# A change to a kernel

A Trainium2 kernel in raw Bass for eight cores. Each change is traced through the code before it is run; then its result is given, and at the end why.

## The inputs

From the reference program:

~~~python
D_MODEL = 1024
BATCH = 8
SEQ = 2048
DEPTH = 1
D_MIX = D_MODEL
CONV_DIM = D_MIX // 2
CONV_KSIZE = 3
SB_HEADS = 8
SB_HEAD_DIM = 64
SB_DIM = SB_HEADS * SB_HEAD_DIM
Q_BLOCK = 128
D_FF = 4 * D_MODEL
N_MOD = 6
EPS = 1e-6
IN_SPLITS = (CONV_DIM, 2 * CONV_DIM, 3 * CONV_DIM,
             3 * CONV_DIM + SB_DIM, 3 * CONV_DIM + 2 * SB_DIM)
D_IN = 3 * CONV_DIM + 3 * SB_DIM
def setup_inputs(seed: int = 0) -> dict:
    key = jax.random.key(seed)
    ks = jax.random.split(key, 20)
    f32 = jnp.float32
    nrm = lambda k, shape, s: jax.random.normal(k, shape, f32) * s
    return {
        "x": nrm(ks[0], (BATCH, SEQ, D_MODEL), 1.0),
        "c": nrm(ks[1], (BATCH, D_MODEL), 1.0),
        "w_ada": nrm(ks[2], (D_MODEL, N_MOD * D_MODEL), D_MODEL ** -0.5),
        "b_ada": nrm(ks[3], (N_MOD * D_MODEL,), 0.01),
        "norm1_g": 1.0 + nrm(ks[4], (D_MODEL,), 0.02),
        "w_in": nrm(ks[5], (D_MODEL, D_IN), D_MODEL ** -0.5),
        "conv_w": nrm(ks[6], (CONV_KSIZE, CONV_DIM), CONV_KSIZE ** -0.5),
        "q_norm_g": 1.0 + nrm(ks[7], (SB_HEAD_DIM,), 0.02),
        "k_norm_g": 1.0 + nrm(ks[8], (SB_HEAD_DIM,), 0.02),
        "conv_out_g": 1.0 + nrm(ks[9], (CONV_DIM,), 0.02),
        "attn_out_g": 1.0 + nrm(ks[10], (SB_DIM,), 0.02),
        "w_out": nrm(ks[11], (D_MIX, D_MODEL), D_MIX ** -0.5),
        "norm2_g": 1.0 + nrm(ks[12], (D_MODEL,), 0.02),
        "w_ff1": nrm(ks[13], (D_MODEL, D_FF), D_MODEL ** -0.5),
        "w_ff2": nrm(ks[14], (D_FF, D_MODEL), D_FF ** -0.5),
    }
~~~

## The kernel

This version passes the check below. Parts that the changes do not touch are left out, as marked.

~~~python
import numpy as np
import ml_dtypes
import concourse.bass as bass
import concourse.mybir as mybir
from contextlib import ExitStack
from concourse.bass_utils import run_bass_kernel_spmd
F32 = mybir.dt.float32
BF16 = mybir.dt.bfloat16
AF = mybir.ActivationFunctionType
ALU = mybir.AluOpType
S = 2048
D = 1024
DIN = 3072
DFF = 4096
EPS = 1e-6
KB = 1024
NV = 96
V_C, V_BADA, V_G1, V_G2, V_CONV, V_GQ, V_GK, V_GMIX = 0, 8, 56, 64, 72, 84, 85, 86
C_ID, C_TRI, C_COMP, C_BLK, C_ONES, C_NEGM = 0, 128, 256, 384, 512, 640
SM_MODT = 0
SM_A1, SM_S1, SM_A2, SM_S2 = 48, 56, 64, 72
SM_SC32 = 80
SM_SS1, SM_RS1, SM_SS2, SM_RS2 = 88, 104, 120, 136
SM_SSM, SM_RSM = 152, 184
SM_HALO = 216
SM_C64, SM_EPS = 224, 225
NTT = 4
UNITS = []
# ... lines 29 to 32 left out
NU = len(UNITS)
COMPS = [sum(1 for u in UNITS[:n] if u[2] > 0) for n in range(NU + 1)]
LASTU = [n for n, u in enumerate(UNITS) if u[2] == 0]
def qlo_of(n):
    i, c, kb = UNITS[n]
    return max(0, kb - 4 * i) * 128
FSTEPS = [(0, 0), (1, 0), (2, 0), (3, 0)] + [(q, t) for q in (3, 0, 1, 2) for t in (1, 2, 3)]
HALVES = ("Q", "V", "C", "F1", "F2")
ADA_HEAD = (2, 0, 3, 1)
ADA_MID = (6, 7, 8, 9, 4, 5, 11, 10)
GATE = (4, 5, 10, 11)
TURN1 = ()
TURN2 = (1, 2, 3)
def on_act(task):
    k = task[0]
    if k == "T":
        return task[1] == 0 and (task[2] > 3 or task[2] % 2 == 0)
    if k == "N":
        return task[1] > 0 and task[2] % 2 == 0
    if k == "F1":
        return task[1] >= 4
    return False
def apart(task):
    return task[0] == "Q" and task[1] == 0 and task[2] < 7
def group(task):
    return task[:-1] if task[0] in HALVES else task
def filler():
    conv = lambda t: [("C", t, j, p, h) for j in range(4) for p in range(3) for h in range(2)]
    norm = lambda t: [("T", t, kc) for kc in range(8)] if t not in TURN1 else []
    qk = lambda t, m: [("Q", t, m, 0), ("Q", t, m, 1), ("Q", t, 4 + m, 0), ("Q", t, 4 + m, 1)]
    val = lambda t, m: [("V", t, m, 0), ("V", t, m, 1)]
    out = lambda t: [("O", t, tbi, fh, p) for tbi in range(4) for fh in range(2) for p in range(2)]
    norm2 = lambda t: [("N", t, kc) for kc in range(8)] if t not in TURN2 else []
    f1 = lambda s: [("F1", s, ffc, h) for ffc in range(8) for h in range(2)]
    f2 = lambda s: [("F2", s, tbi, fh, h) for tbi in range(4) for fh in range(2) for h in range(2)]
    def weave(a, b, n):
        return [x for i in range(max(len(a), len(b)) // n + 1) for x in a[i * n:i * n + n] + b[i * n:i * n + n]]
    q = norm(0) + [("A", ci) for ci in ADA_HEAD]
    q += [("Q", 0, m, h) for h in range(2) for m in range(7)] + [("Q", 0, 7, h) for h in range(2)]
    for m in (3, 2, 1, 0):
        q += val(0, m)
    q += norm(1)
    qkv = lambda t: [x for m in range(4) for x in qk(t, m) + val(t, m)]
    q += weave(qkv(1), conv(0)[:12], 6) + conv(0)[12:] + [("A", 6)] + norm(2) + [("A", 7)]
    q += weave(qkv(2), conv(1)[:12], 6) + conv(1)[12:] + [("A", 8), ("A", 9)] + norm(3)
    q3 = weave(qkv(3), conv(2)[:6], 6)
    q += q3[:20] + [("A", 4)] + q3[20:] + [("A", 5)] + conv(2)[6:] + [("A", 11)] + conv(3)[:CUT] + out(0) + conv(3)[CUT:] + [("A", 10)] + norm2(0)
    for s in range(4):
        q += f1(s) + f2(s)
    q += out(1) + out(2) + norm2(1) + out(3) + f1(4) + norm2(2) + f2(4) + f1(5) + norm2(3)
    q += f2(5) + f1(6)
    for s in range(7, 16):
        q += f1(s) + f2(s - 1)
    q += f2(15)
    return q
MM = 0.2155
DMA_RATE = 0.34
DMA_LATER = 0.25
TAIL = {"PA": 0.163 + 0.152, "PD": 0.163 + 0.106, "PP": 0.0, "AP": 0.1 + 0.144, "AD": 0.1 + 0.102, "AA": 0.1 + 0.2, "DP": 0.085 + 0.146, "DA": 0.085 + 0.146, "DD": 0.085 + 0.105,
        "PM": 0.3, "AM": 0.3, "DM": 0.2, "MP": 0.0, "MA": 0.0, "MD": 0.0, "MM": 0.0}
SWITCH = {("f", "v"): 0.094, ("v", "s"): 0.121, ("s", "f"): 0.104, ("v", "f"): 0.104, ("f", "s"): 0.1, ("s", "v"): 0.1}
def modes(t):
    if t[0] != "PB":
        return "ff"
    n = t[1]
    first = "v" if avs_of(n) else "s"
    if n >= NU:
        return first + "v"
    return first + ("f" if UNITS[n][2] >= 4 * UNITS[n][0] and not MASK else "s")
def took(e, t):
# ... lines 103 to 130 left out
        return 0.26
    if k == "VY":
        return 0.6
    if k == "VS":
        return 0.345
    if k == "C":
        return (0.6, 0.68, 1.2)[t[3]]
    if k == "CT":
        return (0.39, 0.73, 0.66)[t[3]]
    if k == "F1":
        return 0.61 if on_act(t) else 1.41
    if k == "A":
        return 0.61 if t[1] in GATE else (0.4 if t[1] < 2 else 0.09)
    return {"X": 1.14, "XN": 0.665, "T": 0.455, "TM": 0.25, "QB": 0.665, "V": 0.6, "SC": 0.08, "SA": 0.08, "AF": 0.3, "W": 1.2, "O": 0.67, "NS": 1.15, "NN": 0.67,
            "N": 0.455, "F2": 1.41}[k]
PAIR = True
NA = 3
MASK = False
FIRST8 = ("V", 0, 0, 1)
LATE1 = None
LATE2 = 0
QFIRST = 2
ALIAS = False
def avs_of(n):
    if not PAIR:
        return [n - 3] if 3 <= n < NU + 3 else []
    return [u for u in (n - 4, n - 3) if 0 <= u < NU] if n % 2 == 0 else []
def pb_of(u):
    return next(n for n in range(u + 3, u + 5) if u in avs_of(n))
PB_END = max(pb_of(u) for u in range(NU)) + 1
def held_for(t):
    k = t[0]
    if k == "C" and t[3] == 2:
        return 0.7
    if k in ("F1", "F2"):
        return 0.7
    return None
def evictor(g):
    k = g[0]
    if k == "Q":
        return "D", ("QB",) + g[1:]
    if k == "QB" or on_act(g):
        return "A", g
    return "D", g
HOLD = 0.0
AGE_A, AGE_D, AGE_S = 0, 0.5, 16
LOOK = 25
CUT = 24
def plan():
    q = filler()
    U = lambda i, c, kb: UNITS.index((i, c, kb))
    ops, first = {}, {}
    def op(e, t, *pre):
        ops[(e, t)] = [x for x in pre if x is not None]
    Q = ("Q", "V", "C")
# ... lines 186 to 191 left out
    tile_ops = lambda t, kinds: [("P", x) for x in q if x[0] in kinds and x[1] == t and x[-1] == 1]
    for x in q:
# ... lines 194 to 253 left out
                    op("D", ("NS", t, tbi), ("D", x), *tile_ops(2, Q), ("P", ("C", 3, 3, 0, 1)))
# ... lines 255 to 261 left out
        if k == "F1":
# ... lines 263 to 266 left out
            else:
# ... lines 268 to 270 left out
                ops[("P", x)] += [("A" if on_act(("N", t, kc)) else "D", ("N", t, kc)) for kc in range(4, 8)]
                if on_act(g):
                    op("A", g, ("P", x), ("D", f1[n - 2]), ("M", ("out", 0)), ("A", f1[n - 1]) if on_act(f1[n - 1]) else None)
                op("D", g, ("A", g) if on_act(g) else ("P", x), ("P", ("F2", s - 2, 3, 1, 1)) if s >= 2 else None, ("D", f1[n - 1]) if n else None)
        if k == "F2":
            s, tbi, fh, h = x[1:]
            if h == 0:
                op("P", x, ("M", ("w2", s if s < 4 else -1, FSTEPS[s][0])), *[("D", ("F1", s, f)) for f in range(8)])
            else:
                op("D", x[:-1], ("P", x), ("D", ("A", 10)), ("D", ("A", 11)))
    for t in TURN1:
        for kc in range(8):
            op("D", ("TM", t, kc), *[("M", ("turn1", t, b)) for b in range(4)])
    for t in TURN2:
        for kc in range(8):
            op("A" if on_act(("N", t, kc)) else "D", ("N", t, kc), *[("M", ("turn2", t, b)) for b in range(4)])
    for t in range(4):
        for b in range(4):
            op("D" if t else "A", ("X", t, b), ("M", ("x", t, b)), (("M", ("turn1", t - 1, b)) if t - 1 in TURN1 else ("P", ("T", t - 1, 7))) if t else None)
            op("D", ("XN", t, b), ("A", ("XR", t, b // 2)))
        for p in range(2):
            op("A", ("XR", t, p), ("D" if t else "A", ("X", t, 2 * p)), ("D" if t else "A", ("X", t, 2 * p + 1)))
        op("A", ("RS", t), ("D", ("SC", t, 3)), ("D", ("SA", t, 3)))
        for p in range(2):
            op("A", ("NR", t, p), *[("A" if t else "D", ("NS", t, b)) for b in (2 * p, 2 * p + 1)])
        for b in range(4):
            op("D", ("NN", t, b), ("A", ("NR", t, b // 2)), (("M", ("turn2", t - 1, b)) if t - 1 in TURN2 else ("P", ("N", t - 1, 7))) if t else None, ("M", ("out", 0)) if t else None)
    op("D", ("AF",), *[("D", ("A", c)) for c in (6, 7, 8, 9)])
    for kc in range(8):
        op("D", ("W", kc), ("M", ("wo", kc)), ("D", ("A", 4)), ("D", ("A", 5)), *tile_ops(3, ("Q",)))
    for n, (i, c, kb) in enumerate(UNITS):
        op("P", ("PA", n), ("A", ("AL", n)), ("A", ("AR", n - 1)) if n else None, ("P", ("PA", n - 1)) if n else None)
        op("P", ("PB", n), ("A", ("AU", n - 1)) if n else None, ("D", ("QB", i, c)), ("D", ("QB", i, 4 + c)), ("P", ("PB", n - 1)) if n else None)
        op("A", ("AU", n), ("P", ("PB", n)), ("D", ("VA", n - 4)) if n >= 4 else None)
        if MASK and kb >= 4 * i:
            op("D", ("VM", n), ("A", ("AU", n)))
        op("A", ("AL", n), ("A", ("AU", n)) if not MASK or kb < 4 * i else ("D", ("VM", n)), ("P", ("PA", n - 2)) if n >= 3 else None)
        op("A", ("AR", n), ("P", ("PA", n)), ("D", ("VA", n - 2)) if n >= 2 else None)
        op("D", ("VA", n), ("A", ("AR", n)), ("P", ("PB", pb_of(n - NA))) if n >= NA else None)
        if kb == 0:
# ... lines 311 to 326 left out
    def move(queue, name, mb, *pre):
        op("M", name, *pre)
        dma[queue].append((name, mb))
# ... lines 330 to 338 left out
            move("S", ("turn1", t, b), 0.0, ("D", ("XN", t, b)), *tile_ops(t - 2, Q))
# ... lines 340 to 343 left out
        move("S", ("wo", kc), 0.5, ("D", ("W", kc - 4)) if kc >= 4 else None, *(tile_ops(3, ("V",)) if kc < 4 else []))
    move("S", ("g2b",), 0.5, ("D", ("QB", 3, 7)))
    move("S", ("x1", 0), 2.0, ("D", ("W", 7)), *tile_ops(2, Q))
# ... lines 347 to 382 left out
    after, left = {}, {}
# ... lines 384 to 396 left out
    user, bank, free = {}, {}, {}
    group_open = [None]
    mode = ["f"]
    seq = [0]
    def done(o, at):
        fin[o] = at
        for s in after.get(o, []):
            left[s] -= 1
            if left[s] == 0:
                admit(s)
    def admit(o):
        ready[o] = max([fin[p] + TAIL[p[0] + o[0]] for p in ops[o]] + [0.0])
        if o[0] in open_:
            open_[o[0]].append(o)
# ... lines 411 to 417 left out
    def banks():
        if ("P", FIRST8) not in fin:
            return range(8)
        out = [5, 6, 7]
        if ("A", ("AU", NU - 1)) in fin:
            out = [0, 1] + out
        if ("A", ("AR", NU - 1)) in fin:
            out = [2, 3] + out
        if ("D", ("VY", 15)) in fin:
            out = [4] + out
        return sorted(out)
    INF = 1e9
# ... lines 430 to 482 left out
        def key(o):
            x = o[1]
            if x[0] in att:
                return (ready[o] - (AGE_A if e == "A" else AGE_D), att[x[0]], x[1])
            if x[0] in ("Q", "QB", "QE"):
                return (ready[o] - QFIRST, 4, 0)
            if x[0] in slow and e == "D" and (x[0] != "XN" or x[1] != 1):
                return (ready[o] + AGE_S, 9, 0)
            return (ready[o], 5, 0)
# ... lines 492 to 567 left out
ORDER, BANK, FREE = plan()
def count():
    fill, aev, vev = {}, {}, {}
    nf = na = nv = 0
    for x in ORDER["P"]:
        if x[0] in ("PA", "PB") or x[0] in HALVES and x[-1] == 0:
            continue
        nf += 1
        fill[group(x)] = nf
    for x in ORDER["A"]:
        if x[0] in ("AU", "AL", "AR"):
            continue
        na += 2 if x[0] in ("XR", "RS", "NR") else 1
        aev[x] = na
    for x in ORDER["D"]:
        k = x[0]
        if k in ("VA", "VY", "VS"):
            continue
        if k == "C":
            nv += (1, 2, 2)[x[3]]
        elif k == "CT":
            nv += (1, 2, 1)[x[3]]
        elif k == "F1":
            nv += 1 if on_act(x) else 2
        else:
            nv += 2 if k in ("AF", "F2") else 1
        vev[x] = nv
    return fill, aev, vev
FILL, AEV, VEV = count()
ARENA = 207872
A_AT = [94, 96, 199]
EARLY = {group(x) for x in ORDER["P"][:ORDER["P"].index(("PB", 0))] if x[0] != "PA" and BANK[group(x)] < 5}
assert all(BANK[group(x)] > 4 for x in ORDER["P"][ORDER["P"].index(("PB", 0)):ORDER["P"].index(("PB", NU - 1))] if x[0] not in ("PA", "PB"))
def build(nc):
    di = lambda n, s, d: nc.dram_tensor(n, s, d, kind="ExternalInput").ap()
    x_d = di("x", [S, D], F32)
    vecs_d = di("vecs", [128, NV], F32)
    cbf_d = di("cbf", [128, 768], BF16)
    bada_d = di("b_ada", [6 * D], F32)
    wada_d = di("w_ada", [12 * 128, 4096], F32)
    win_d = di("w_in", [6 * 128, 4096], F32)
    wout_d = di("w_out", [D, D], F32)
    wff1_d = di("w_ff1", [8 * 128, 4096], F32)
    wff2_d = di("w_ff2", [8 * 128, 4096], F32)
    out_d = nc.dram_tensor("out", [S, D], F32, kind="ExternalOutput").ap()
    es = ExitStack()
    sb = lambda n, s, d: es.enter_context(nc.sbuf_tensor(n, s, d))
    sem = lambda n: es.enter_context(nc.semaphore(n))
    AR = sb("arena", [128, ARENA // 2], BF16)
# ... lines 617 to 621 left out
    PS = [es.enter_context(nc.psum_tensor("ps%d" % i, [128, 1024], F32)) for i in range(4)]
    def bank(b):
        return PS[b // 2][:, (b % 2) * 512:(b % 2) * 512 + 512]
    def bank_bf(b):
        return PS[b // 2][:, (b % 2) * 512:(b % 2) * 512 + 256].bitcast(BF16)
    def pair(k):
        return PS[k][:].rearrange("p (a b) -> p a b", b=512)
    def view(kb, shape, dt):
        off = int(kb * KB)
        n = 1
        for d_ in shape[1:]:
            n *= d_
        a = AR[:, off // 2:(off + n * (4 if dt == F32 else 2)) // 2]
        if dt == F32:
            a = a.bitcast(F32)
        if len(shape) == 3:
            a = a.rearrange("p (a b) -> p a b", b=shape[2])
        return a
    sm = lambda o, n=1: small[:, o:o + n]
    ident = cbf[:, C_ID:C_ID + 128]
    TRI = cbf[:, C_TRI:C_TRI + 128]
    COMP = cbf[:, C_COMP:C_COMP + 128]
    BLK = cbf[:, C_BLK:C_BLK + 128]
    ONES = cbf[:, C_ONES:C_ONES + 128]
    NEGM = cbf[:, C_NEGM:C_NEGM + 128]
# ... lines 647 to 655 left out
    WIN_AT = {3: 106, 4: 114, 5: 122, 1: 130, 2: 138, 0: 146}
    win = [view(WIN_AT[f], [128, 8, 512], BF16) for f in range(6)]
    hT = [view(154 + 8 * i, [128, 8, 512], BF16) for i in range(2)]
    xn = view(170, [128, 4, D], BF16)
# ... lines 660 to 668 left out
    XS_AT = [[40, 44, 48, 52], [56, 60, 64, 68], [48, 52, 64, 68], [48, 52, 64, 68]]
    xs = [[view(o, [128, D], F32) for o in row] for row in XS_AT]
# ... lines 671 to 673 left out
    gate2_b = view(194, [128, D], F32)
    RING_AT = [122, 186, 130, 138, 40, 48, 56, 64]
    ring = [view(o, [128, 4, 1024], BF16) for o in RING_AT]
    X1_AT = [[170, 174, 154, 158], [0, 4, 8, 12], [16, 20, 24, 28], [72, 76, 80, 84]]
    x1 = [[view(o, [128, D], F32) for o in row] for row in X1_AT]
# ... lines 679 to 682 left out
    gT = [view(o, [128, 8, 512], BF16) for o in (178, 146)]
    tmpf = view(201, [128, 512], F32)
    r32 = [view(o, [128, 512], F32) for o in (154, 156)]
    ZP, BP, OB = pair(0), pair(1), 4
    ld_cbf, ld_vecs, ld_g1b, ld_g2b, st_out, st_out0 = [sem(n) for n in ("ld_cbf", "ld_vecs", "ld_g1b", "ld_g2b", "st_out", "st_out0")]
    ld_wah = [sem("ld_wah%d" % i) for i in range(4)]
    ld_wa = sem("ld_wa")
    ld_xs = [[sem("ld_xs%d_%d" % (t, b)) for b in range(4)] for t in range(4)]
# ... lines 691 to 698 left out
    p_fill, a_ev, v_ev = [sem(n) for n in ("p_fill", "a_ev", "v_ev")]
# ... lines 700 to 705 left out
    HEAD_V = max(VEV[evictor(g)[1]] for g in EARLY if evictor(g)[0] == "D")
    HEAD_A = max(AEV[evictor(g)[1]] for g in EARLY if evictor(g)[0] == "A")
    spot = {x: n for n, x in enumerate(ORDER["D"])}
    assert max(spot[g] for g in QBS) == spot[QBS[-1]] == spot[("QB", 3, 7)]
    assert [x for x in ORDER["A"] if x[0] == "QB"] == QBS and [x for x in ORDER["D"] if x[0] == "QB"] == QBS
    assert [x for x in ORDER["A"] if x[0] == "Q"] == [("Q",) + g[1:] for g in QBS]
    def ring_of(s):
        if s < 4:
            return 0, s + 1
        return {3: (0, 4), 0: (4, 1), 1: (0, 5), 2: (4, 2)}[FSTEPS[s][0]]
    @block.sync
    def _(sp):
        for b in range(2):
            sp.dma_start(out=xs[0][b], in_=x_d[b * 128:(b + 1) * 128, :]).then_inc(ld_xs[0][b], 16)
        sp.dma_start(out=vecs[:], in_=vecs_d).then_inc(ld_vecs, 16)
        for b in range(2, 4):
            sp.dma_start(out=xs[0][b], in_=x_d[b * 128:(b + 1) * 128, :]).then_inc(ld_xs[0][b], 16)
        sp.dma_start(out=cbf[:], in_=cbf_d).then_inc(ld_cbf, 16)
        for t in (2, 3):
            for b in range(4):
                tb = 4 * t + b
                sp.wait_ge(v_ev, VEV[("XN", 2, b)] if t == 3 else max(VEV[("XN", t1, b1)] for t1 in range(2) for b1 in range(4)))
                sp.dma_start(out=xs[t][b], in_=x_d[tb * 128:(tb + 1) * 128, :]).then_inc(ld_xs[t][b], 16)
        for t in TURN1:
            sp.wait_ge(p_fill, last_of(("Q", "V", "C"), (t - 2,)))
            for b in range(4):
                sp.wait_ge(v_ev, VEV[("XN", t, b)])
                sp.dma_start(out=hT[t % 2][:, :, b * 128:(b + 1) * 128], in_=xn[:, b, :], transpose=True).then_inc(ld_turn1[t][b], 16)
        if 3 in TURN1:
            for b in range(4):
# ... lines 736 to 738 left out
        sp.dma_start(out=g1b, in_=bada_d[2 * D:3 * D].partition_broadcast(128)).then_inc(ld_g1b, 16)
        sp.dma_start(out=wo32[0], in_=wout_d[0:128, :]).then_inc(ld_wo[0], 16)
        sp.wait_ge(v_ev, max(VEV[("XN", 3, b)] for b in range(4)))
        sp.dma_start(out=wo32[1], in_=wout_d[128:256, :]).then_inc(ld_wo[1], 16)
# ... lines 743 to 748 left out
        sp.wait_ge(v_ev, VEV[("QB", 3, 7)])
        sp.dma_start(out=gate2_b, in_=bada_d[5 * D:6 * D].partition_broadcast(128)).then_inc(ld_g2b, 16)
        sp.wait_ge(v_ev, VEV[("W", 7)])
        sp.wait_ge(p_fill, last_of(("Q", "V", "C"), (2,)))
        for b in range(4):
            sp.dma_start(out=x1[0][b], in_=x_d[b * 128:(b + 1) * 128, :]).then_inc(ld_x1[0], 16)
        for t in range(1, 4):
            if t == 1:
# ... lines 757 to 759 left out
                sp.wait_ge(ld_ring[1], 16 * 4)
            if t == 3:
                sp.wait_ge(v_a, NU)
            sp.dma_start(out=x1_all[t], in_=x_d[t * 512:(t + 1) * 512, :].rearrange("(b p) n -> p b n", p=128)).then_inc(ld_x1[t], 16)
        for tbi in range(4):
            sp.wait_ge(v_ev, VEV[("F2", 3, tbi, 1)])
            sp.dma_start(out=out_d[tbi * 128:(tbi + 1) * 128, :], in_=x1[0][tbi]).then_inc(st_out0, 16)
        for t in TURN2:
            sp.wait_ge(p_o, NU)
            for b in range(4):
                sp.wait_ge(v_ev, VEV[("NN", t, b)])
                sp.dma_start(out=h2T[t][:, :, b * 128:(b + 1) * 128], in_=xn2[t][:, b, :], transpose=True).then_inc(ld_turn2[t][b], 16)
        for t in range(1, 4):
            for tbi in range(4):
                if (t, tbi) == (3, 3):
                    break
                sp.wait_ge(v_ev, VEV[("F2", 12 + t, tbi, 1)])
                sp.dma_start(out=out_d[t * 512 + tbi * 128:t * 512 + (tbi + 1) * 128, :], in_=x1[t][tbi]).then_inc(st_out, 16)
        for fh in range(2):
            sp.wait_ge(v_ev, VEV[("F2", 15, 3, fh)])
            sp.dma_start(out=out_d[S - 128:S, fh * 512:fh * 512 + 512], in_=x1[3][3][:, fh * 512:fh * 512 + 512]).then_inc(st_out, 16)
        sp.wait_ge(st_out0, 16 * 4)
        sp.wait_ge(st_out, 16 * 13)
    @block.gpsimd
    def _(pool):
        flat = lambda v: v.rearrange("p a b -> p (a b)")
        def ada_src(ci):
            return wada_d[ci * 128:(ci + 1) * 128, :]
        def win_load(f):
            pool.dma_start(out=flat(win[f]), in_=win_d[f * 128:(f + 1) * 128, :]).then_inc(ld_win[f], 16)
        def win_half(f, h, landed):
            pool.dma_start(out=flat(win[f])[:, 2048 * h:2048 * h + 2048], in_=win_d[f * 128:(f + 1) * 128, 2048 * h:2048 * h + 2048]).then_inc(landed, 16)
        def w1_load(q, h, slot):
            pool.dma_start(out=flat(ring[slot]), in_=wff1_d[(2 * q + h) * 128:(2 * q + h + 1) * 128, :]).then_inc(ld_ring[slot], 16)
        def w2_load(q, h, slot):
            pool.dma_start(out=flat(ring[slot]), in_=wff2_d[(2 * q + h) * 128:(2 * q + h + 1) * 128, :]).then_inc(ld_ring[slot], 16)
        for ci in ADA_HEAD:
            if ci == ADA_HEAD[0]:
                pool.wait_ge(ld_xs[0][1], 16)
            pool.dma_start(out=flat(wa_head[ci]), in_=ada_src(ci)).then_inc(ld_wah[ci], 16)
            if ci == ADA_HEAD[1]:
# ... lines 801 to 805 left out
        for b in range(4):
            pool.dma_start(out=xs[1][b], in_=x_d[(4 + b) * 128:(5 + b) * 128, :]).then_inc(ld_xs[1][b], 16)
        for f in (1, 2, 0):
            win_load(f)
# ... lines 810 to 823 left out
        for q in range(1, 4):
            pool.wait_ge(p_fill, FILL[("F1", q - 1, 7)])
            w1_load(q, 0, 0)
            w1_load(q, 1, 1)
            pool.wait_ge(p_fill, FILL[("F2", q - 1, 3, 1)])
            w2_load(q, 0, 2)
            w2_load(q, 1, 3)
# ... lines 831 to 838 left out
        for q, s, base in ((1, 6, 0), (2, 9, 4)):
            pool.wait_ge(p_fill, FILL[("F1", s, 7)])
            w1_load(q, 0, base)
            w1_load(q, 1, base + 1)
            pool.wait_ge(p_fill, FILL[("F2", s, 3, 1)])
            w2_load(q, 0, base + 2)
            w2_load(q, 1, base + 3)
    @block.tensor
    def _(pe):
        def bank_free(g):
            p = FREE[g]
            if p is None:
                return
            if p[0] == "ATT":
                if p[1] < 2:
                    pe.wait_ge(a_u, NU)
                elif p[1] < 4:
                    pe.wait_ge(a_r, NU)
                else:
                    pe.wait_ge(v_ya, 16)
            elif p[0] == "QB" or p[0] in ("T", "N", "F1") and on_act(p):
                pe.wait_ge(a_ev, AEV[p])
            elif p[0] == "Q":
                pe.wait_ge(v_ev, VEV[("QB",) + p[1:]])
            else:
                after = {"F2": 1, "F1": 1}.get(p[0], 0)
                if p[0] == "C":
                    after = (0, 0, 1)[p[3]]
                pe.wait_ge(v_ev, VEV[p] - after)
        def h_ready(t, hs=(0, 1)):
            if t:
                pe.wait_ge(v_ev, max(VEV[("TM" if t in TURN1 else "T", t, kc)] for h in hs for kc in range(4 * h, 4 * h + 4)))
            else:
                if 0 in hs:
                    pe.wait_ge(v_ev, max(VEV[("T", 0, kc)] for kc in (1, 3)))
                    pe.wait_ge(a_ev, max(AEV[("T", 0, kc)] for kc in (0, 2)))
                if 1 in hs:
                    pe.wait_ge(v_ev, max(VEV[("TM", 0, kc)] for kc in range(4, 8)))
        def fill(task):
# ... lines 878 to 908 left out
            if k == "QB":
                t, it = task[1:]
                bank_free(task)
                pe.wait_ge(a_ev, AEV[("Q", t, it)])
                pe.matmul(bank(BANK[task]), lhsT=BLK, rhs=sq[QBS.index(task) % 2], start=True, stop=True).then_inc(p_fill, 1)
            if k == "V":
# ... lines 915 to 988 left out
            if k == "F1":
# ... lines 990 to 993 left out
                if h == 0:
                    bank_free(g)
                pe.wait_ge(v_ev, max(VEV[("N", t, kc)] for kc in range(4 * h, 4 * h + 4) if not on_act(("N", t, kc))))
                if t:
                    pe.wait_ge(a_ev, max(AEV[("N", t, kc)] for kc in range(4 * h, 4 * h + 4, 2)))
                pe.wait_ge(ld_ring[base + h], 16 * loads)
                for kc in range(4 * h, 4 * h + 4):
                    last = pe.matmul(bank(BANK[g]), lhsT=ring[base + h][:, kc % 4, ffc * 128:(ffc + 1) * 128], rhs=h2T[t][:, kc, :], start=kc == 0, stop=kc == 7)
                if h == 1:
                    last.then_inc(p_fill, 1)
            if k == "F2":
                s, tbi, fh, h = task[1:]
                g = task[:-1]
                base, loads = ring_of(s)
                if h == 0:
                    bank_free(g)
                    pe.wait_ge(v_ev, max(VEV[("F1", s, f)] for f in range(8)))
                pe.wait_ge(ld_ring[base + 2 + h], 16 * loads)
                for ffc in range(4 * h, 4 * h + 4):
                    last = pe.matmul(bank(BANK[g]), lhsT=gT[s % 2][:, ffc, tbi * 128:(tbi + 1) * 128], rhs=ring[base + 2 + h][:, ffc % 4, fh * 512:(fh + 1) * 512], start=ffc == 0, stop=ffc == 7)
                if h == 1:
                    last.then_inc(p_fill, 1)
        def remainders(n):
            qlo = qlo_of(n)
            start = UNITS[n][2] == 4 * UNITS[n][0] + 3
            if n and UNITS[n - 1][2] > 0:
                qp = qlo_of(n - 1)
                pe.wait_ge(a_r, n)
                for h in range(2):
                    last = pe.matmul(BP[:, h, qp:512], lhsT=COMP, rhs=sp_v[(n - 1) % 3][:, h, qp:512], start=False, stop=False, skip_group_check=True)
                last.then_inc(p_comp, 1)
            elif n:
                pe.wait_ge(a_r, n)
            pe.wait_ge(a_sp, n + 1)
            for h in range(2):
                last = pe.matmul(BP[:, h, qlo:512], lhsT=TRI, rhs=sp_v[n % 3][:, h, qlo:512], start=start, stop=False, skip_group_check=True)
            last.then_inc(p_b, 1)
# ... lines 1031 to 1044 left out
        def scores(n):
# ... lines 1046 to 1059 left out
                for h in range(2):
                    last = pe.matmul(ZP[:, h, qlo:qlo + 128], lhsT=ident, rhs=NEGM, start=False, stop=True, skip_group_check=True)
            last.then_inc(p_z, 1)
        for x in ORDER["P"]:
            if x[0] == "PA":
                remainders(x[1])
            elif x[0] == "PB":
                for u in avs_of(x[1]):
                    weighted(u)
                if x[1] < NU:
                    scores(x[1])
            else:
                fill(x)
    @block.scalar
    def _(act):
        def part(task):
            k = task[0]
            if k == "X":
                b = task[2]
                act.wait_ge(ld_xs[0][b], 16)
                act.activation(out=xn[:, b, :], in_=xs[0][b], func=AF.Square, accum_out=sm(SM_SS1 + b), scale=float(D) ** -0.5).then_inc(a_ev, 1)
            if k == "XR":
                t, p = task[1:]
                e, col = AEV[task], 4 * t + 2 * p
                if t == 0:
                    act.wait_ge(a_ev, max(AEV[("X", t, b)] for b in range(2 * p, 2 * p + 2)))
                else:
                    act.wait_ge(v_ev, max(VEV[("X", t, b)] for b in range(2 * p, 2 * p + 2)))
                act.activation(out=sm(SM_SS1 + col, 2), in_=sm(SM_SS1 + col, 2), func=AF.Ln, bias=sm(SM_EPS)).then_inc(a_ev, 1)
                act.wait_ge(a_ev, e - 1)
                act.activation(out=sm(SM_RS1 + col, 2), in_=sm(SM_SS1 + col, 2), func=AF.Exp, scale=-0.5).then_inc(a_ev, 1)
            if k == "T":
                t, kc = task[1:]
                act.wait_ge(p_fill, FILL[task])
                if kc > 3:
                    act.activation(out=hT[0][:, kc, :], in_=bank_bf(BANK[task]), func=AF.Identity).then_inc(a_ev, 1)
                else:
                    act.wait_ge(v_mod1, 2)
                    act.activation(out=hT[0][:, kc, :], in_=bank_bf(BANK[task]), func=AF.Identity, scale=sm(SM_A1 + kc), bias=sm(SM_S1 + kc)).then_inc(a_ev, 1)
            if k == "Q":
                t, it = task[1:3]
                n = QBS.index(("QB", t, it))
                if n >= 2:
                    act.wait_ge(p_fill, FILL[QBS[n - 2]])
                act.wait_ge(p_fill, FILL[task])
                act.activation(out=sq[n % 2], in_=bank(BANK[task]), func=AF.Square).then_inc(a_ev, 1)
            if k == "QB":
                n = QBS.index(task)
                if n >= 2:
                    act.wait_ge(v_ev, VEV[QBS[n - 2]])
                act.wait_ge(p_fill, FILL[task])
                act.activation(out=rin[n % 2], in_=bank(BANK[task]), func=AF.Ln, bias=sm(SM_C64)).then_inc(a_ev, 1)
            if k == "QE":
                n = QBS.index(("QB",) + task[1:])
                act.wait_ge(a_ev, AEV[QBS[n]])
                act.activation(out=rin[n % 2], in_=rin[n % 2], func=AF.Exp, scale=-0.5).then_inc(a_ev, 1)
            if k == "RS":
                t = task[1]
                e = AEV[task]
                act.wait_ge(v_ev, VEV[("SC", t, 3)])
                act.wait_ge(v_ev, VEV[("SA", t, 3)])
                act.activation(out=sm(SM_SSM + 8 * t, 8), in_=sm(SM_SSM + 8 * t, 8), func=AF.Ln, scale=1.0 / 512, bias=sm(SM_EPS)).then_inc(a_ev, 1)
                act.wait_ge(a_ev, e - 1)
                act.activation(out=sm(SM_RSM + 8 * t, 8), in_=sm(SM_SSM + 8 * t, 8), func=AF.Exp, scale=-0.5).then_inc(a_ev, 1)
            if k == "NS":
                t, tbi = task[1:]
                act.wait_ge(v_ev, VEV[("O", t, tbi, 1, 1)])
                act.wait_ge(p_fill, FILL[("F1", 3, 7)])
                if t > 1:
                    act.wait_ge(a_ev, AEV[("NS", t - 1, tbi)])
                act.activation(out=junk2[:, tbi, :], in_=x1[t][tbi], func=AF.Square, accum_out=sm(SM_SS2 + 4 * t + tbi), scale=float(D) ** -0.5).then_inc(a_ev, 1)
            if k == "NR":
                t, p = task[1:]
                e, col = AEV[task], 4 * t + 2 * p
                if t:
                    act.wait_ge(a_ev, max(AEV[("NS", t, b)] for b in (2 * p, 2 * p + 1)))
                else:
                    act.wait_ge(v_ev, max(VEV[("NS", t, b)] for b in (2 * p, 2 * p + 1)))
                act.activation(out=sm(SM_SS2 + col, 2), in_=sm(SM_SS2 + col, 2), func=AF.Ln, bias=sm(SM_EPS)).then_inc(a_ev, 1)
                act.wait_ge(a_ev, e - 1)
                act.activation(out=sm(SM_RS2 + col, 2), in_=sm(SM_SS2 + col, 2), func=AF.Exp, scale=-0.5).then_inc(a_ev, 1)
            if k == "N":
                t, kc = task[1:]
# ... lines 1143 to 1146 left out
                else:
                    act.wait_ge(p_fill, FILL[task])
                    if t == 3:
                        act.wait_ge(v_a, NU)
                act.activation(out=h2T[t][:, kc, :], in_=h2T[t][:, kc, :] if t in TURN2 else bank_bf(BANK[task]), func=AF.Identity, scale=sm(SM_A2 + kc), bias=sm(SM_S2 + kc)).then_inc(a_ev, 1)
            if k == "F1":
                n = F1S.index(task)
                act.wait_ge(st_out0, 16 * 4)
                act.wait_ge(v_ev, VEV[F1S[n - 2]])
                act.wait_ge(p_fill, FILL[task])
                act.activation(out=r32[n % 2], in_=bank(BANK[task]), func=AF.Relu).then_inc(a_ev, 1)
        act.wait_ge(ld_vecs, 16)
        act.activation(out=sm(SM_SC32, 8), in_=vecs[:, V_C:V_C + 8], func=AF.Silu).then_inc(a_sc, 1)
        act.wait_ge(v_const, 4)
        for x in ORDER["A"]:
            if x[0] == "AU":
# ... lines 1163 to 1166 left out
                act.wait_ge(p_z, n + 1)
                act.activation(out=u_v[n % 4][:, :, qlo:512], in_=ZP[:, :, qlo:512], func=AF.Exp, scale=8.0).then_inc(a_u, 1)
            elif x[0] == "AL":
                n = x[1]
# ... lines 1171 to 1174 left out
                act.wait_ge(a_u, n + 1)
                act.activation(out=sp_v[n % 3][:, :, qlo:512], in_=u_v[n % 4][:, :, qlo:512], func=AF.Ln, bias=1.0).then_inc(a_sp, 1)
            elif x[0] == "AR":
                n = x[1]
# ... lines 1179 to 1181 left out
                act.wait_ge(p_b, n + 1)
                act.activation(out=r_v[n % 2][:, :, qlo:512], in_=BP[:, :, qlo:512], func=AF.Exp, scale=-1.0).then_inc(a_r, 1)
            else:
                part(x)
    @block.vector
    def _(dve):
        cw = lambda j, k: vecs[:, V_CONV + 3 * j + k:V_CONV + 3 * j + k + 1]
        def part(task):
            k = task[0]
            if k == "X":
# ... lines 1192 to 1194 left out
                else:
                    dve.wait_ge(p_fill, FILL[("T", t - 1, 7)])
                dve.wait_ge(ld_xs[t][b], 16)
                dve.scalar_tensor_tensor(out=xn[:, b, :], in0=xs[t][b], scalar=1.0 / D, in1=xs[t][b], op0=ALU.mult, op1=ALU.mult, accum_out=sm(SM_SS1 + 4 * t + b)).then_inc(v_ev, 1)
            if k == "XN":
                t, b = task[1:]
                dve.wait_ge(a_ev, AEV[("XR", t, b // 2)])
                dve.tensor_scalar_mul(out=xn[:, b, :], in0=xs[t][b], scalar1=sm(SM_RS1 + 4 * t + b)).then_inc(v_ev, 1)
            if k == "T":
                t, kc = task[1:]
                if t >= 2:
                    dve.wait_ge(p_fill, last_of(("Q", "V", "C"), (t - 2,)))
                dve.wait_ge(p_fill, FILL[task])
                dve.tensor_scalar(out=hT[t % 2][:, kc, :], in0=bank_bf(BANK[task]), scalar1=sm(SM_A1 + kc), scalar2=sm(SM_S1 + kc), op0=ALU.mult, op1=ALU.add).then_inc(v_ev, 1)
            if k == "TM":
                t, kc = task[1:]
# ... lines 1211 to 1213 left out
                else:
                    dve.wait_ge(a_ev, AEV[("T", 0, kc)])
                dve.tensor_scalar(out=hT[t % 2][:, kc, :], in0=hT[t % 2][:, kc, :], scalar1=sm(SM_A1 + kc), scalar2=sm(SM_S1 + kc), op0=ALU.mult, op1=ALU.add).then_inc(v_ev, 1)
            if k == "QB":
                t, it = task[1:]
                f, c = it // 4, it % 4
                dst = q_v[t % 2][:, c, :] if f == 0 else k_v[:, c, t * 512:(t + 1) * 512]
                if f == 0 and t >= 2:
                    dve.wait_ge(p_z, sum(1 for u in UNITS if u[0] <= t - 2))
                dve.wait_ge(a_ev, AEV[("QE", t, it)])
                dve.scalar_tensor_tensor(out=dst, in0=bank(BANK[("Q", t, it)]), scalar=vecs[:, V_GQ + f:V_GQ + f + 1], in1=rin[QBS.index(task) % 2], op0=ALU.mult, op1=ALU.mult).then_inc(v_ev, 1)
            if k == "V":
                t, tbi = task[1:3]
                dve.wait_ge(p_fill, FILL[task])
                dve.tensor_copy(v_v[:, 4 * t + tbi, :], bank(BANK[task])).then_inc(v_ev, 1)
            if k == "C":
# ... lines 1230 to 1237 left out
                if p == 1:
# ... lines 1239 to 1245 left out
                    dve.wait_ge(p_fill, FILL[task])
                    dve.tensor_tensor(out=cu[:, 2:514], in0=b, in1=csb, op=ALU.mult).then_inc(v_ev, 1)
                if p == 2:
                    ydst = yc[t][:, j, :]
# ... lines 1250 to 1252 left out
                    dve.wait_ge(p_fill, FILL[task])
                    dve.tensor_tensor(out=ydst, in0=b, in1=acc, op=ALU.mult).then_inc(v_ev, 1)
                    dve.wait_ge(v_ev, e - 1)
                    if n:
                        dve.wait_ge(p_fill, FILL[SCS[n - 1]])
                    dve.tensor_tensor(out=ysq, in0=ydst, in1=ydst, op=ALU.mult).then_inc(v_ev, 1)
            if k == "CT":
                t, j, n = task[1:]
# ... lines 1261 to 1265 left out
                if n == 1:
                    dve.tensor_copy(sm(SM_HALO + 2 * j, 2), cu[:, 512:514]).then_inc(v_ev, 1)
                    dve.scalar_tensor_tensor(out=acc, in0=cu[:, 1:513], scalar=cw(j, 1), in1=acc, op0=ALU.mult, op1=ALU.add).then_inc(v_ev, 1)
                if n == 2:
                    dve.scalar_tensor_tensor(out=acc, in0=cu[:, 0:512], scalar=cw(j, 0), in1=acc, op0=ALU.mult, op1=ALU.add).then_inc(v_ev, 1)
            if k in ("SC", "SA"):
                t, j = task[1:]
# ... lines 1273 to 1276 left out
                else:
                    dve.wait_ge(v_ev, VEV[(k, t, j - 1)])
                    dve.tensor_tensor(out=col, in0=bank(BANK[task])[:, 0:4], in1=col, op=ALU.add).then_inc(v_ev, 1)
            if k == "A":
                ci = task[1]
# ... lines 1282 to 1284 left out
                if ci in GATE:
# ... lines 1286 to 1289 left out
                    dst = (g1b if ci < 6 else gate2_b)[:, half * 512:(half + 1) * 512]
                    dve.tensor_tensor(out=dst, in0=b, in1=dst, op=ALU.add).then_inc(v_ev, 1)
                else:
                    dve.tensor_tensor(out=sm(SM_MODT + 4 * ci, 4), in0=b[:, 0:4], in1=vecs[:, V_BADA + 4 * ci:V_BADA + 4 * ci + 4], op=ALU.add).then_inc(v_ev, 1)
                if ci < 2:
                    o = 4 * ci
                    dve.wait_ge(v_ev, max(VEV[("A", ci)], VEV[("A", ci + 2)]))
                    dve.scalar_tensor_tensor(out=sm(SM_A1 + o, 4), in0=sm(SM_MODT + 8 + o, 4), scalar=1.0, in1=vecs[:, V_G1 + o:V_G1 + o + 4], op0=ALU.add, op1=ALU.mult).then_inc(v_mod1, 1)
                    dve.tensor_copy(sm(SM_S1 + o, 4), sm(SM_MODT + o, 4)).then_inc(v_mod1, 1)
                    dve.wait_ge(v_mod1, 2 * ci + 2)
            if k == "AF":
                dve.wait_ge(v_ev, max(VEV[("A", ci)] for ci in range(6, 10)))
                dve.scalar_tensor_tensor(out=sm(SM_A2, 8), in0=sm(SM_MODT + 32, 8), scalar=1.0, in1=vecs[:, V_G2:V_G2 + 8], op0=ALU.add, op1=ALU.mult).then_inc(v_ev, 1)
                dve.tensor_copy(sm(SM_S2, 8), sm(SM_MODT + 24, 8)).then_inc(v_ev, 1)
            if k == "W":
# ... lines 1305 to 1307 left out
                dve.wait_ge(p_fill, last_of(("Q",), (3,)))
                dve.scalar_tensor_tensor(out=wog[:, kc, :], in0=wo32[kc % 4], scalar=vecs[:, V_GMIX + kc:V_GMIX + kc + 1], in1=g1b, op0=ALU.mult, op1=ALU.mult).then_inc(v_ev, 1)
            if k == "O":
                t, tbi, fh, p = task[1:]
                dst = x1[t][tbi][:, fh * 512:(fh + 1) * 512]
                dve.wait_ge(ld_x1[t], 16 if t else 64)
                dve.wait_ge(a_ev, AEV[("RS", t)])
                if p:
                    dve.wait_ge(v_ev, VEV[("O", t, tbi, fh, 0)])
                dve.wait_ge(p_fill, FILL[task])
                dve.scalar_tensor_tensor(out=dst, in0=bank(BANK[task]), scalar=sm(SM_RSM + 8 * t + 4 * p + tbi), in1=dst, op0=ALU.mult, op1=ALU.add).then_inc(v_ev, 1)
            if k == "NS":
                t, tbi = task[1:]
                dve.wait_ge(v_ev, max(VEV[("O", t, tbi, 1, 1)], VEV[("O", t, tbi, 0, 1)]))
                dve.wait_ge(p_fill, FILL[("C", 3, 3, 0)])
                dve.scalar_tensor_tensor(out=xn2[t][:, tbi, :], in0=x1[t][tbi], scalar=1.0 / D, in1=x1[t][tbi], op0=ALU.mult, op1=ALU.mult, accum_out=sm(SM_SS2 + 4 * t + tbi)).then_inc(v_ev, 1)
            if k == "NN":
                t, tbi = task[1:]
                dve.wait_ge(a_ev, AEV[("NR", t, tbi // 2)])
                if t:
                    if t - 1 in TURN2:
# ... lines 1329 to 1331 left out
                    dve.wait_ge(st_out0, 16 * 4)
                dve.tensor_scalar_mul(out=xn2[t][:, tbi, :], in0=x1[t][tbi], scalar1=sm(SM_RS2 + 4 * t + tbi)).then_inc(v_ev, 1)
            if k == "N":
                t, kc = task[1:]
# ... lines 1336 to 1341 left out
                if t == 0:
                    dve.wait_ge(p_fill, last_of(("Q", "V", "C"), (3,)))
                dve.tensor_scalar(out=h2T[t][:, kc, :], in0=h2T[t][:, kc, :] if t in TURN2 else bank_bf(BANK[task]), scalar1=sm(SM_A2 + kc), scalar2=sm(SM_S2 + kc), op0=ALU.mult, op1=ALU.add).then_inc(v_ev, 1)
            if k == "F1":
                s, ffc = task[1:3]
                e, n = VEV[task], F1S.index(task)
                if s >= 2:
                    dve.wait_ge(p_fill, FILL[("F2", s - 2, 3, 1)])
                if s == 0:
                    dve.wait_ge(p_fill, max(FILL[("A", 10)], FILL[("A", 11)]))
                if on_act(task):
                    dve.wait_ge(a_ev, AEV[task])
                    r = r32[n % 2]
                else:
                    dve.wait_ge(p_fill, FILL[task])
                    r = tmpf
                    dve.wait_ge(v_ev, e - 2)
                    dve.tensor_scalar_max(out=r, in0=bank(BANK[task]), scalar1=0.0).then_inc(v_ev, 1)
                    dve.wait_ge(v_ev, e - 1)
                dve.tensor_tensor(out=gT[s % 2][:, ffc, :], in0=r, in1=r, op=ALU.mult).then_inc(v_ev, 1)
            if k == "F2":
                s, tbi, fh = task[1:4]
                e, t = VEV[task], FSTEPS[s][1]
                dst = x1[t][tbi][:, fh * 512:(fh + 1) * 512]
                dve.wait_ge(p_fill, FILL[task])
                dve.wait_ge(v_ev, e - 2)
                dve.tensor_tensor(out=tmpf, in0=bank(BANK[task]), in1=gate2_b[:, fh * 512:(fh + 1) * 512], op=ALU.mult).then_inc(v_ev, 1)
                dve.wait_ge(v_ev, e - 1)
                dve.tensor_tensor(out=dst, in0=dst, in1=tmpf, op=ALU.add).then_inc(v_ev, 1)
        dve.memset(sm(SM_EPS), EPS).then_inc(v_const, 1)
        dve.memset(sm(SM_C64), 64.0 * EPS).then_inc(v_const, 1)
        dve.memset(sm(SM_SS1, 16), 0.0).then_inc(v_const, 1)
        dve.memset(sm(SM_SS2, 16), 0.0).then_inc(v_const, 1)
        dve.wait_ge(a_sc, 1)
        dve.wait_ge(ld_cbf, 16)
        dve.tensor_copy(scbf[:], sm(SM_SC32, 8)).then_inc(v_scb, 1)
        for kc in range(8):
            dve.tensor_scalar_mul(out=scb[:, kc, :], in0=ONES, scalar1=sm(SM_SC32 + kc)).then_inc(v_scb, 1)
        for x in ORDER["D"]:
            if x[0] == "VA":
                n = x[1]
                qlo = qlo_of(n)
                if n >= NA:
                    dve.wait_ge(p_o, n - NA + 1)
                dve.wait_ge(a_r, n + 1)
                dve.tensor_tensor(out=a_v[n % NA][:, :, qlo:512], in0=u_v[n % 4][:, :, qlo:512], in1=r_v[n % 2][:, :, qlo:512], op=ALU.mult).then_inc(v_a, 1)
            elif x[0] == "VY":
                m = x[1]
# ... lines 1390 to 1397 left out
                dve.wait_ge(p_o, LASTU[m] + 1)
                dve.tensor_copy(dst, bank(OB)).then_inc(v_ya, 1)
            elif x[0] == "VS":
                m = x[1]
# ... lines 1402 to 1404 left out
                dve.wait_ge(v_ya, m + 1)
                dve.tensor_tensor(out=yasq, in0=dst, in1=dst, op=ALU.mult).then_inc(v_yasq, 1)
            else:
                part(x)
    es.close()
def prep_inputs(inputs):
# ... lines 1411 to 1435 left out
    for b in range(x.shape[0]):
# ... lines 1437 to 1442 left out
        vecs[:, V_GQ] = np.tile(f(inputs["q_norm_g"]), 2)
        vecs[:, V_GK] = np.tile(f(inputs["k_norm_g"]), 2)
# ... lines 1445 to 1450 left out
_CACHE = {}
def kernel(**inputs):
    in_maps = prep_inputs(inputs)
    if "nc" not in _CACHE:
        nc = bass.Bass("TRN2", target_bir_lowering=False)
        build(nc)
        _CACHE["nc"] = nc
    nc = _CACHE["nc"]
    res = run_bass_kernel_spmd(nc, in_maps, core_ids=list(range(8)))
    out = np.stack([np.asarray(r["out"], dtype=np.float32) for r in res.results], axis=0)
    return out
~~~

## The check

Each version is built for the chip and then run in the instruction-level simulator with its race detector on. The run must end, and the outputs must be finite and agree with the reference within bounds. A version can fail by a data race, a semaphore race, a deadlock, NaN or inf, wrong values, a read of memory that it has not written, or a refusal by the build. The simulator fills memory that was never written with NaN and refuses most reads of bytes that still belong to an earlier tile.

## Change 1, to the kernel above

~~~diff
--- before.py
+++ after.py
@@ -54,6 +54,8 @@
     return False
 def apart(task):
     return task[0] == "Q" and task[1] == 0 and task[2] < 7
+def x_on_act(t, b):
+    return t == 0 or t == 1 and b in XACT
 def group(task):
     return task[:-1] if task[0] in HALVES else task
 def filler():
@@ -146,6 +148,7 @@
 PAIR = True
 NA = 3
 MASK = False
+XACT = (1, 3)
 FIRST8 = ("V", 0, 0, 1)
 LATE1 = None
 LATE2 = 0
@@ -286,10 +289,10 @@
             op("A" if on_act(("N", t, kc)) else "D", ("N", t, kc), *[("M", ("turn2", t, b)) for b in range(4)])
     for t in range(4):
         for b in range(4):
-            op("D" if t else "A", ("X", t, b), ("M", ("x", t, b)), (("M", ("turn1", t - 1, b)) if t - 1 in TURN1 else ("P", ("T", t - 1, 7))) if t else None)
+            op("A" if x_on_act(t, b) else "D", ("X", t, b), ("M", ("x", t, b)), (("M", ("turn1", t - 1, b)) if t - 1 in TURN1 else ("P", ("T", t - 1, 7))) if t else None)
             op("D", ("XN", t, b), ("A", ("XR", t, b // 2)))
         for p in range(2):
-            op("A", ("XR", t, p), ("D" if t else "A", ("X", t, 2 * p)), ("D" if t else "A", ("X", t, 2 * p + 1)))
+            op("A", ("XR", t, p), *[("A" if x_on_act(t, b) else "D", ("X", t, b)) for b in (2 * p, 2 * p + 1)])
         op("A", ("RS", t), ("D", ("SC", t, 3)), ("D", ("SA", t, 3)))
         for p in range(2):
             op("A", ("NR", t, p), *[("A" if t else "D", ("NS", t, b)) for b in (2 * p, 2 * p + 1)])
@@ -595,6 +598,9 @@
     return fill, aev, vev
 FILL, AEV, VEV = count()
 ARENA = 207872
+LAST, SPARE = ("F2", 15, 3, 1), ("F2", 15, 2, 0)
+assert BANK[LAST] != BANK[SPARE] != BANK[("F2", 15, 3, 0)]
+assert [x for x in ORDER["P"] if x[0] not in ("PA", "PB")][-1][:-1] == LAST == ORDER["D"][-1]
 A_AT = [94, 96, 199]
 EARLY = {group(x) for x in ORDER["P"][:ORDER["P"].index(("PB", 0))] if x[0] != "PA" and BANK[group(x)] < 5}
 assert all(BANK[group(x)] > 4 for x in ORDER["P"][ORDER["P"].index(("PB", 0)):ORDER["P"].index(("PB", NU - 1))] if x[0] not in ("PA", "PB"))
@@ -775,11 +781,11 @@
                     break
                 sp.wait_ge(v_ev, VEV[("F2", 12 + t, tbi, 1)])
                 sp.dma_start(out=out_d[t * 512 + tbi * 128:t * 512 + (tbi + 1) * 128, :], in_=x1[t][tbi]).then_inc(st_out, 16)
-        for fh in range(2):
-            sp.wait_ge(v_ev, VEV[("F2", 15, 3, fh)])
-            sp.dma_start(out=out_d[S - 128:S, fh * 512:fh * 512 + 512], in_=x1[3][3][:, fh * 512:fh * 512 + 512]).then_inc(st_out, 16)
+        for lo, hi, done in ((0, 512, VEV[("F2", 15, 3, 0)]), (512, 768, VEV[LAST]), (768, 1024, VEV[LAST] + 2)):
+            sp.wait_ge(v_ev, done)
+            sp.dma_start(out=out_d[S - 128:S, lo:hi], in_=x1[3][3][:, lo:hi]).then_inc(st_out, 16)
         sp.wait_ge(st_out0, 16 * 4)
-        sp.wait_ge(st_out, 16 * 13)
+        sp.wait_ge(st_out, 16 * 14)
     @block.gpsimd
     def _(pool):
         flat = lambda v: v.rearrange("p a b -> p (a b)")
@@ -1009,6 +1015,15 @@
                     bank_free(g)
                     pe.wait_ge(v_ev, max(VEV[("F1", s, f)] for f in range(8)))
                 pe.wait_ge(ld_ring[base + 2 + h], 16 * loads)
+                if g == LAST:
+                    for n in range(2 if h else 0):
+                        if n:
+                            pe.wait_ge(v_ev, VEV[SPARE])
+                        for ffc in range(8):
+                            last = pe.matmul(bank(BANK[(LAST, SPARE)[n]])[:, 0:256], lhsT=gT[s % 2][:, ffc, tbi * 128:(tbi + 1) * 128],
+                                             rhs=ring[base + 2 + ffc // 4][:, ffc % 4, fh * 512 + n * 256:fh * 512 + n * 256 + 256], start=ffc == 0, stop=ffc == 7)
+                        last.then_inc(p_fill, 1)
+                    return
                 for ffc in range(4 * h, 4 * h + 4):
                     last = pe.matmul(bank(BANK[g]), lhsT=gT[s % 2][:, ffc, tbi * 128:(tbi + 1) * 128], rhs=ring[base + 2 + h][:, ffc % 4, fh * 512:(fh + 1) * 512], start=ffc == 0, stop=ffc == 7)
                 if h == 1:
@@ -1075,16 +1090,19 @@
         def part(task):
             k = task[0]
             if k == "X":
-                b = task[2]
-                act.wait_ge(ld_xs[0][b], 16)
-                act.activation(out=xn[:, b, :], in_=xs[0][b], func=AF.Square, accum_out=sm(SM_SS1 + b), scale=float(D) ** -0.5).then_inc(a_ev, 1)
+                t, b = task[1:]
+                if t:
+                    act.wait_ge(p_fill, FILL[("T", t - 1, 7)])
+                act.wait_ge(ld_xs[t][b], 16)
+                act.activation(out=xn[:, b, :], in_=xs[t][b], func=AF.Square, accum_out=sm(SM_SS1 + 4 * t + b), scale=float(D) ** -0.5).then_inc(a_ev, 1)
             if k == "XR":
                 t, p = task[1:]
                 e, col = AEV[task], 4 * t + 2 * p
-                if t == 0:
-                    act.wait_ge(a_ev, max(AEV[("X", t, b)] for b in range(2 * p, 2 * p + 2)))
-                else:
-                    act.wait_ge(v_ev, max(VEV[("X", t, b)] for b in range(2 * p, 2 * p + 2)))
+                for b in range(2 * p, 2 * p + 2):
+                    if x_on_act(t, b):
+                        act.wait_ge(a_ev, AEV[("X", t, b)])
+                    else:
+                        act.wait_ge(v_ev, VEV[("X", t, b)])
                 act.activation(out=sm(SM_SS1 + col, 2), in_=sm(SM_SS1 + col, 2), func=AF.Ln, bias=sm(SM_EPS)).then_inc(a_ev, 1)
                 act.wait_ge(a_ev, e - 1)
                 act.activation(out=sm(SM_RS1 + col, 2), in_=sm(SM_SS1 + col, 2), func=AF.Exp, scale=-0.5).then_inc(a_ev, 1)
@@ -1363,6 +1381,15 @@
                 s, tbi, fh = task[1:4]
                 e, t = VEV[task], FSTEPS[s][1]
                 dst = x1[t][tbi][:, fh * 512:(fh + 1) * 512]
+                if task == LAST:
+                    for n in range(2):
+                        w = slice(n * 256, n * 256 + 256)
+                        dve.wait_ge(p_fill, FILL[task] + n)
+                        dve.wait_ge(v_ev, e - 2 + 2 * n)
+                        dve.tensor_tensor(out=tmpf[:, w], in0=bank(BANK[(LAST, SPARE)[n]])[:, 0:256], in1=gate2_b[:, fh * 512 + n * 256:fh * 512 + n * 256 + 256], op=ALU.mult).then_inc(v_ev, 1)
+                        dve.wait_ge(v_ev, e - 1 + 2 * n)
+                        dve.tensor_tensor(out=dst[:, w], in0=dst[:, w], in1=tmpf[:, w], op=ALU.add).then_inc(v_ev, 1)
+                    return
                 dve.wait_ge(p_fill, FILL[task])
                 dve.wait_ge(v_ev, e - 2)
                 dve.tensor_tensor(out=tmpf, in0=bank(BANK[task]), in1=gate2_b[:, fh * 512:(fh + 1) * 512], op=ALU.mult).then_inc(v_ev, 1)
~~~

### Trace

1. The hunks, in order.
- `x_on_act(t, b)` and `XACT = (1, 3)`: X tasks (1,1) and (1,3) are assigned to ScalarE.
- `plan()`: X and XR operations get the matching engine prefix.
- `LAST = ("F2", 15, 3, 1)`, `SPARE = ("F2", 15, 2, 0)`, with asserts on banks and order.
- Sync: the last store becomes three pieces of columns 0:512, 512:768 and 768:1024; `st_out` is awaited at 16*14.
- Tensor: LAST becomes two 256-column groups in two banks, with two `p_fill` increments.
- Scalar: X takes any t, and XR waits per block.
- Vector: LAST becomes four instructions on halves of `tmpf` and `dst`, with four `v_ev` increments.

2. Who runs X(1,b)? The op key is ("A", X) for b = 1, 3 and ("D", X) for b = 0, 2. `count()` walks ORDER["A"] and adds 1 for X, matching the single `.then_inc(a_ev, 1)`. ORDER["D"] no longer holds those two, so VEV has no such key. Does a printed line still ask for one? XR was the only reader, and it now branches: XR(1,0) waits on VEV[X(1,0)] and AEV[X(1,1)]; XR(1,1) on VEV[X(1,2)] and AEV[X(1,3)]. XR(0,p) waits twice on `a_ev`, and XR(2,p), XR(3,p) twice on `v_ev`. No printed lookup misses; the left-out plan and pool lines cannot be checked.

3. Does ScalarE overwrite `xn[:, 1, :]` too early? The older content came from XN(0,1) and is read by the tile-0 transposes. The new line `act.wait_ge(p_fill, FILL[("T", t - 1, 7)])` gives FILL[T(0,7)], the same event as the Vector form. The transpose waits sit in left-out `fill` lines. TensorE matmuls complete in program order, so the last counted transpose covers the earlier ones. TURN1 is empty, so T(0,7) exists as a fill. The plan lists ("P", ("T", 0, 7)) as a predecessor, so the wait is not placed ahead of its producer.

4. Is `xs[1][b]` present and kept? Pool loads it with `.then_inc(ld_xs[1][b], 16)`, and ScalarE waits for 16 on `ld_xs[t][b]`, the same buffer's own semaphore. The next writers of 64 and 68 KiB are the t = 2 loads, which wait for the maximum VEV of all XN in tiles 0 and 1. XN(1,3) waits for XR(1,1), which waits for X(1,3). The ScalarE read is finished by then.

5. Can the scratch output of ScalarE land after XN(1,1)? XN waits `a_ev` at AEV[XR(1,0)], the second of XR's two increments. The first instruction of XR waits for AEV[X(1,1)]. So X completes before XN writes the slice. XN(1,0) and XN(1,2) write other slices.

6. Statistic columns: ScalarE writes SM_SS1+5 and +7, and Vector writes +4 and +6. XR(1,0) reads 4:6 and XR(1,1) reads 6:8, after both producers. The memset of 16 columns is covered by `act.wait_ge(v_const, 4)` before ORDER["A"] starts. Scaling before the square by 1024^-0.5 gives x²/1024, equal to the Vector formula. The operands are SBUF and legal.

7. LAST on TensorE. FSTEPS has four head entries, then (3,1..3), (0,1..3), (1,1..3), (2,1..3); index 15 is (2,3). `ring_of(15)` is (4,2): base 4, loads 2. For h = 0 the code runs `bank_free`, the wait on all F1(15), and waits for slot 6, then does `range(0)` and returns. No increment is lost, because h = 0 never had one. For h = 1 it waits for slot 7. The n = 0 loop reads slots 6 and 7 by `ffc // 4`; both were awaited by then. Each product is [128,128] by [128,256] into 256 columns.
n = 0: columns 512:768, `p_fill` reaches FILL[LAST]. n = 1: columns 768:1024, `p_fill` reaches FILL[LAST]+1. The assert makes LAST the final fill, so no later FILL number shifts.

8. Is the spare bank free? `pe.wait_ge(v_ev, VEV[SPARE])` waits for both Vector instructions of F2(15,2,0), the multiply that reads the bank included. The fills after SPARE in `filler()` are (2,1), (3,0) and LAST. The asserts keep LAST and (3,0) off that bank, but not (2,1). Could (2,1) have taken it? Its fill follows SPARE's directly, when SPARE's bank is still waiting for its slow eviction, while `banks()` by then returns eight banks. Attention has ended, so reuse on that very next group would need nearly all the others busy. The picking lines are left out, so this is likely rather than proved. If they did coincide, the n = 1 write could meet the (2,1) read.

9. Bank conflicts among the halves: during n = 1 TensorE writes SPARE's bank while Vector may read LAST's first half or (3,0). Both are different banks by the assert. The Trainium skill's PSUM page says that a `first_mm` clears bits over its whole bank; each half has its own bank, so n = 1 clears nothing of n = 0.

10. Vector counts. With e = VEV[LAST], the count before LAST is e-2.
- n = 0: wait FILL, wait e-2, multiply to e-1, wait e-1, add to e.
- n = 1: wait FILL+1, wait e, multiply to e+1, wait e+1, add to e+2.
The halves of `tmpf` are written before their reads, and an earlier reader of `tmpf` finished by e-2. The assert `LAST == ORDER["D"][-1]` means that the two extra increments disturb no later number. Each multiply has one PSUM tensor input and one SBUF input, which is legal.

11. Does the final store read finished bytes? Piece 0:512 waits VEV[(3,0)], 512:768 waits e, and 768:1024 waits e+2. The second add writes only 768:1024, disjoint from the second DMA. Store count: 4+4+3 = 11, plus 3, is 14, and 16*14 matches. Only the full total is awaited, so the sharing of `st_out` makes no ambiguous wait.

12. Can the end cycle? n = 1 waits for an earlier Vector task, whose fill precedes LAST. Vector's n = 0 needs only the first increment. No cycle forms. The reschedule might trip an assert on QB order; `plan()` is deterministic, but its result is not visible. Vector and ScalarE Q orders keep their old dependencies.

13. Every printed count, range and buffer closes. The riskiest new access is the n = 1 matmul into SPARE's bank, closed by `pe.wait_ge(v_ev, VEV[SPARE])` with the bank assert, leaving only the unlikely coincidence with (2,1). The forecast is a pass, with a small residue for that bank and for asserts over the changed schedule.

Verdict before the run: it passes the check (chance of passing: 86 in 100).

### Result

The version passed the check. It also gave the right result on a Trainium2 chip.

## Why change 1 passed

A near version failed with a data race:

~~~text
PsumBankConflict: PSUM bank conflict (core 0): DVE READ(ps0) and the earlier PE WRITE(ps0) both use PSUM bank 0, partitions 0-31, and nothing orders them: the earlier instruction is PE instruction #5064 and engine DVE is only synchronized with PE instructions through #5056.
Prior Instruction I-8041 :  PE Matmult out=[dt.float32@ps0_set+256:[[1024, 128], [1, 256]]] in=[dt.bfloat16@arena_set+36608:[[103936, 128], [1, 256]], dt.bfloat16@arena_set+78720:[[103936, 128], [1, 128]]] start_tensor_calc=False stop_tensor_calc=True tile_size=(128, 128) tile_position=(0, 0)  update:S[p_fill]++1
[cut]
~~~

From that version to this one:

~~~diff
--- before.py
+++ after.py
@@ -599,5 +599,6 @@
 FILL, AEV, VEV = count()
 ARENA = 207872
-LAST = ("F2", 15, 3, 1)
+LAST, SPARE = ("F2", 15, 3, 1), ("F2", 15, 2, 0)
+assert BANK[LAST] != BANK[SPARE] != BANK[("F2", 15, 3, 0)]
 assert [x for x in ORDER["P"] if x[0] not in ("PA", "PB")][-1][:-1] == LAST == ORDER["D"][-1]
 A_AT = [94, 96, 199]
@@ -1017,6 +1018,8 @@
                 if g == LAST:
                     for n in range(2 if h else 0):
+                        if n:
+                            pe.wait_ge(v_ev, VEV[SPARE])
                         for ffc in range(8):
-                            last = pe.matmul(bank(BANK[g])[:, n * 256:n * 256 + 256], lhsT=gT[s % 2][:, ffc, tbi * 128:(tbi + 1) * 128],
+                            last = pe.matmul(bank(BANK[(LAST, SPARE)[n]])[:, 0:256], lhsT=gT[s % 2][:, ffc, tbi * 128:(tbi + 1) * 128],
                                              rhs=ring[base + 2 + ffc // 4][:, ffc % 4, fh * 512 + n * 256:fh * 512 + n * 256 + 256], start=ffc == 0, stop=ffc == 7)
                         last.then_inc(p_fill, 1)
@@ -1384,5 +1387,5 @@
                         dve.wait_ge(p_fill, FILL[task] + n)
                         dve.wait_ge(v_ev, e - 2 + 2 * n)
-                        dve.tensor_tensor(out=tmpf[:, w], in0=bank(BANK[task])[:, w], in1=gate2_b[:, fh * 512 + n * 256:fh * 512 + n * 256 + 256], op=ALU.mult).then_inc(v_ev, 1)
+                        dve.tensor_tensor(out=tmpf[:, w], in0=bank(BANK[(LAST, SPARE)[n]])[:, 0:256], in1=gate2_b[:, fh * 512 + n * 256:fh * 512 + n * 256 + 256], op=ALU.mult).then_inc(v_ev, 1)
                         dve.wait_ge(v_ev, e - 1 + 2 * n)
                         dve.tensor_tensor(out=dst[:, w], in0=dst[:, w], in1=tmpf[:, w], op=ALU.add).then_inc(v_ev, 1)
~~~

The place most easily broken is the split of `LAST` into two 256-column matmul groups, because TensorE writes the second group while Vector multiplies the first. In the near version both halves lay in `bank(BANK[g])`. Vector's first multiply waited only for `FILL[task]`, the first group's increment. The message shows that: the Vector read uses PSUM bank 0 and is synchronized with PE only through #5056, while PE #5064, eight matmuls later, writes offset 256 of `ps0` and carries `update:S[p_fill]++1`. The columns are disjoint, but the rule, stated by the message and by the Trainium skill's PSUM page, goes by bank and partition quadrant, not by address.

This version sends n = 1 to `bank(BANK[(LAST, SPARE)[n]])[:, 0:256]`. `assert BANK[LAST] != BANK[SPARE] != BANK[("F2", 15, 3, 0)]` keeps that bank apart from the one Vector may still read for `LAST` or for (3,0). `pe.wait_ge(v_ev, VEV[SPARE])` holds the new write until the earlier read of the spare bank is finished.

The assert does not name ("F2", 15, 2, 1), which is filled between SPARE and (3,0). The check's pass means that it caused no conflict in this schedule. The chip run gave the right result.

The trace in hindsight. The forecast was right. Steps 8 and 9 decided it: the wait on SPARE's eviction and separate banks for the two halves. Recounts agree: the tail stores are 11 + 3 = 14, `v_ev` ends at e+2, and `ring_of(15)` is (4, 2). Step 4 has one slip: by `XS_AT[1] = [56, 60, 64, 68]` the two buffers that ScalarE now reads, `xs[1][1]` and `xs[1][3]`, lie at 60 and 68 KiB, not 64 and 68. No t = 2 load writes 60 KiB, so its argument covers only `xs[1][3]`. The first later writer of 60 KiB is not in the printed lines, and for `xs[1][1]` only the check's pass settles the question. Step 8's doubt about (2,1), left to an argument of likelihood because the picking lines are left out, is settled for this schedule by the check's pass, as is step 12's about asserts over the new order. Step 3 rested on left-out `fill` lines for the transposes' waits, and step 2 on left-out plan lines.

To carry over. When one PSUM result is split so that Vector evicts the first part while TensorE computes the next, check that the parts lie in different banks or partition quadrants, not merely different columns. Check also that the borrowed bank's last reader is awaited, and that every group filled in between is on another bank or finished.
